# Two-layer modulated transformer with attention, pooling and product-key experts

A Trainium2 kernel in raw Bass, and a series of changes to it. Each change is traced through the code, then its result is given.

`order_of_units` fixes one list of tensor-engine units, split into class A (banks `bankA`) and class D (banks `bankD`), and the tensor and scalar engines walk that list in the same order. A unit's results are announced by `a_full` or `d_full`, its bank is handed back by `a_free` or `d_free`, and unit n of a class may start once unit n-2 of that class has been freed. The sync engine streams weight chunks into the two halves of `wch` and loads the `ADA_LATER` slices into `adaw`, a view of `sq`. The vector engine applies modulation, norms, softmax normalisation, pooling and top-k routing, while the scalar engine does the activations and most bank copies. The experts run in loops of `Fori` over weights that are split into a high and a low part, ordered by counting semaphores.

## The inputs

The reference program's inputs, by name, type and shape:

~~~text
x_prompt: float32 [1, 128, 1024]
x_sample: float32 [1, 512, 1024]
cache_k: float32 [1, 1, 128, 2, 128]
cache_v: float32 [1, 1, 128, 2, 128]
c: float32 [1, 1024]
c_ctx: float32 [1024]
ada_w: float32 [2, 1024, 6144]
ada_b: float32 [2, 6144]
norm_mix_g: float32 [2, 1024]
norm_ffn_g: float32 [2, 1024]
final_norm_g: float32 [1024]
attn_w_qkv: float32 [1, 1024, 1536]
attn_q_norm_g: float32 [1, 128]
attn_k_norm_g: float32 [1, 128]
attn_w_o: float32 [1, 1024, 1024]
pool_w: float32 [1, 4, 256, 256]
pool_scale: float32 [1, 1024]
peer_wq: float32 [2, 1024, 2048]
peer_keys: float32 [2, 8, 2, 128, 128]
peer_u: float32 [2, 16384, 1024]
peer_v: float32 [2, 16384, 1024]
~~~

## The kernel

This version passes the check below. Parts that the changes do not touch are left out, as marked.

~~~python
from contextlib import ExitStack
import numpy as np
import concourse.bass as bass
from concourse import mybir
ALU = mybir.AluOpType
ACT = mybir.ActivationFunctionType
AX = mybir.AxisListType
F32 = mybir.dt.float32
U32 = mybir.dt.uint32
P = 128
D = 1024
K = D // P
DEPTH = 2
TS, TP = 512, 128
T = TS + TP
TILES = T // P
SEGS = ((0, TS), (TS, T))
NH, NKV, HD = 8, 2, 128
KT = (P + TS) // P
SCALE = HD ** -0.5
EPS = 1e-6
WINDOWS = (2, 4, 8, 16)
PH, NKEY, TOPK = 8, 128, 16
HP = 2 * PH
NE = NKEY * NKEY
CH = 512
NADA = 6 * D // CH
NMIX = 2 * D // CH
PAD = 8
PW = PAD + TS + 2 * PAD + TP + PAD
PSEG = ((PAD, PAD + TS), (3 * PAD + TS, 3 * PAD + T))
LOWEST = -3.0e38
RING = 4
ROWS = 8
ITERS = P // ROWS
GROUP = 4
GROUPS = NKEY // GROUP
ST = TS // P
TB = 64
HOT = 4
SLOTS = 4
TILE_ORDER = (TILES - 1,) + tuple(range(ST))
F32R = mybir.dt.float32r
O_C = 0
O_B = O_C + 2 * K
O_G = O_B + DEPTH * 6 * K
O_H = O_G + 5 * K
O_PS = O_H + 2
N_SMALL = O_PS + K
C_ID, C_ONE, C_ROT, C_IO, C_SEL = 0, P, 2 * P, 3 * P, 4 * P
N_CONST = 4 * P + 2
CG = 4
CW = P // CG
ADA_FIRST = [(0, j) for j in range(NMIX)]
ADA_MID = [(0, j) for j in range(NMIX, 5 * D // CH)]
ADA_LATER = [(0, j) for j in range(5 * D // CH, NADA)] + [(1, j) for j in range(NADA)]
def order_of_units():
    def ada(some, i):
        return ([(("ada",) + some[i], "A")] if i < len(some) else []) + ([(("adat",) + some[i - 1], "A")] if i else [])
    o = []
    for i in range(NMIX + 1):
        o += ada(ADA_FIRST, i)
    o += [(("norm", 0), "A")]
    for s in range(NH + NKV + 2):
        if s < NH + NKV:
            o.append((("proj", s), "A"))
        if 1 <= s < NH + NKV + 1:
            o.append((("hsum", s - 1), "A"))
        if s >= 2:
            o.append((("rot", s - 2), "D"))
    o += [(("v", t), "A") for t in range(TILES)]
    n_att = NH * TILES
    for n in range(n_att + 3):
        if n < n_att:
            o.append((("score", n), "A"))
        if n % 6 < 2 and n // 6 < len(ADA_MID):
            o.append((("adat" if n % 6 else "ada",) + ADA_MID[n // 6], "A"))
        if 2 <= n < n_att + 2:
            o.append((("pt", n - 2), "D"))
        if n >= 3 and (n - 3) % TILES == TILES - 1:
            o.append((("pv", (n - 3) // TILES), "A"))
    o += [(("wo", m), "D") for m in range(K)]
    for L in range(DEPTH):
        if L:
            o += [(("norm", 2), "A")]
            o += [(("pool", m), "D") for m in range(K)]
        o += [(("norm", 2 * L + 1), "A")]
        for c in range(HP):
            o.append((("wq", L, c), "A"))
            if L == 0 and c:
                o += ada(ADA_LATER, c - 1)
        o += [(("htok", L), "A"), (("ob", L), "D")]
    o += [(("norm", 4), "A")]
    return o
def build(nc, ins, outs):
    xT_d, small_d, const_d, trig_d, inv_d, ck_d, cv_d, ada_d, qkv_d, wo_d, pw_d, wq_d, keys_d, u_d, v_d, uT_d = ins
    y_d, nk_d, nv_d = outs
    ORDER = order_of_units()
    A, Dn = {}, {}
    for name, cls in ORDER:
        table = A if cls == "A" else Dn
        table[name] = len(table)
    chunks = [(("ada",) + a, ("ada",) + a) for a in ADA_FIRST]
    chunks += [(("qkv", 0), ("proj", 3)), (("qkv", 1), ("proj", 7)), (("qkv", 2), ("v", TILES - 1))]
    chunks += [(("ada",) + a, ("ada",) + a) for a in ADA_MID]
    chunks += [(("wo", 0), ("wo", 3)), (("wo", 1), ("wo", 7))]
    chunks += [(("wq", 0, i), ("wq", 0, 4 * i + 3)) for i in range(4)]
    chunks += [(("pool",), ("pool", K - 1))]
    chunks += [(("wq", 1, i), ("wq", 1, 4 * i + 3)) for i in range(4)]
    CN = {c[0]: n for n, c in enumerate(chunks)}
    with ExitStack() as ctx:
        def sb(name, shape, dt=F32, where=None):
            return (where or ctx).enter_context(nc.sbuf_tensor(name, shape, dt))
        def sem(name):
            return ctx.enter_context(nc.semaphore(name))
        bankA = [ctx.enter_context(nc.psum_tensor(f"bankA{i}", [P, 1024], F32)) for i in range(2)]
        bankD = [ctx.enter_context(nc.psum_tensor(f"bankD{i}", [P, 1024], F32)) for i in range(2)]
        gates_d = nc.dram_tensor("gates_scratch", [TS // TB, P, NKEY, TB], F32).ap()
        xT = sb("xT", [P, K, T])
        hT = sb("hT", [P, K, T])
        small = sb("small", [P, N_SMALL])
        const = sb("const", [P, N_CONST])
        epsb = sb("epsb", [P, 1])
        cs = sb("cs", [P, K, CW])
        mod = sb("mod", [P, DEPTH, 6, K, 2])
        amod = sb("amod", [P, DEPTH, 2, K, 2])
        idx = sb("idx", [P, P], U32)
        gate = sb("gate", [P, P])
        aval = sb("aval", [P, P])
        actg = sb("actg", [P, P])
        a8 = sb("a8", [P, ROWS])
        idxc = sb("idxc", [P, 2, RING], U32)
        ident = const[:, C_ID:C_ID + P]
        ones = const[:, C_ONE:C_ONE + P]
        rotp = const[:, C_ROT:C_ROT + P]
        iota = const[:, C_IO:C_IO + P]
        fold = const[:, C_SEL:C_SEL + 2]
        with ExitStack() as front:
            std = sb("std", [P, T], where=front)
            keys = sb("keys", [P, HP, NKEY], where=front)
            adar = sb("adar", [P, 2, CH], where=front)
            with ExitStack() as att:
                trig = sb("trig", [P, 2, TS], where=att)
                kA = sb("kA", [P, NKV, KT * P], where=att)
                kP = sb("kP", [P, NKV, P], where=att)
                vA = sb("vA", [P, KT, NKV * HD], where=att)
                vP = sb("vP", [P, NKV * HD], where=att)
# ... lines 148 to 155 left out
                with ExitStack() as wide:
                    qT = sb("qT", [P, HP, T], where=wide)
                    wch = sb("wch", [P, 2, K * CH], where=wide)
                    sq = sb("sq", [P, K, T], where=wide)
                with ExitStack() as gb:
                    pickT = sb("pickT", [P, 3, P], where=gb)
                    hot = sb("hot", [P, SLOTS, 2, HOT, P], where=gb)
                    gbuf = sb("gbuf", [P, 2, NKEY, TB], where=gb)
            QT, OT = qT[:, 0:NH, :], qT[:, NH:2 * NH, :]
            adaw = sq[:, :, :].rearrange("p k t -> p (k t)")[:, 0:K * CH]
            PT = sq[:, :, :].rearrange("p k t -> p (k t)").rearrange("p (b j q) -> p b j q", b=2, j=KT)
            with ExitStack() as rt:
                sc = sb("sc", [P, 2, TILES, NKEY], where=rt)
                sc2 = sb("sc2", [P, 2, TILES, NKEY], where=rt)
                cand = sb("cand", [P, TILES, TOPK * TOPK], where=rt)
                cand2 = sb("cand2", [P, TILES, TOPK * TOPK], where=rt)
# ... lines 172 to 208 left out
        chunk_ready = [sem(f"chunk_ready{i}") for i in range(2)]
        row_ready = [sem(f"row_ready{i}") for i in range(RING)]
        a_full = sem("a_full")
        a_free = sem("a_free")
        d_full = sem("d_full")
        d_free = sem("d_free")
        adaw_ready = sem("adaw_ready")
        cond_ready = sem("cond_ready")
        cs_zeroed = sem("cs_zeroed")
        x_ready = sem("x_ready")
        sq_ready = sem("sq_ready")
        scaled = sem("scaled")
        h_ready = sem("h_ready")
        hsq_ready = sem("hsq_ready")
        qn_ready = sem("qn_ready")
# ... lines 224 to 274 left out
        def _(sp):
# ... lines 276 to 285 left out
            def store_gates(L):
                for b in range(TS // TB):
                    n = L * (TS // TB) + b
                    sp.wait_ge(g_out, (n + 1) * (TB // HOT) + 2)
                    sp.dma_start(gates_d[b], gbuf[:, b % 2, :, :]).then_inc(stored[b % 2], 16)
            def expert_loads(L):
                def load_u(q, e, slot):
                    sp.wait_ge(ul_ready, q + 1)
                    sp.dma_start(uraw[:, slot, :], uT_d[L, bass.ds(e, 1)].rearrange("o p n -> (o p) n")).then_inc(uraw_ready[slot], 16)
                def group(g, last=False):
                    for c in range(GROUP):
                        e = g * GROUP + c
                        q = e + L * NKEY
                        sp.wait_ge(vl_ready, q + 1)
                        sp.dma_start(vraw[:, c % 2, :], v_d[L, bass.ds(e * P, P), :] if not last
                                     else v_d[L, e * P:(e + 1) * P, :]).then_inc(vraw_ready[c % 2], 16)
                        if c % 2 == 0:
                            s2 = c // 2
                            sp.wait_ge(wm_ready, q + 2)
                            src = gates_d[:, :, bass.ds(e, 2), :] if not last else gates_d[:, :, e:e + 2, :]
                            sp.dma_start(gp[:, s2, :, :, :].rearrange("p b i t -> p b (i t)"),
                                         src.rearrange("b p i t -> p b (i t)")).then_inc(gp_ready[s2], 16)
                        if not (last and c >= 2):
                            load_u(q + 2, e + 2, c % 2)
                sp.wait_ge(dense_begun, L + 1)
                load_u(L * NKEY, 0, 0)
                load_u(L * NKEY + 1, 1, 1)
                with sp.Fori(0, GROUPS - 1) as g:
                    group(g)
                group(GROUPS - 1, last=True)
            def load_later(i0, i1):
                for i in range(i0, i1):
                    sp.wait_ge(a_full, A[("ada",) + ADA_LATER[i - 1] if i else ("norm", 1)] + 1)
                    L, j = ADA_LATER[i]
                    sp.dma_start(adaw, ada_d[L, j]).then_inc(adaw_ready, 16)
            for i in range(2):
                sp.sem_inc(stored[i], 16)
            sp.dma_start(small[:, :], small_d).then_inc(small_ready, 16)
            for n, (name, last) in enumerate(chunks):
                if name == ("wq", 0, 2):
                    load_later(0, 4)
                if name == ("wq", 0, 3):
                    load_later(4, 8)
                if n >= 2 and name not in (("pool",), ("wq", 1, 0)):
                    u = chunks[n - 2][1]
                    if u in A:
                        sp.wait_ge(a_full, A[u] + 1)
                    else:
                        sp.wait_ge(d_full, Dn[u] + 1)
                src = source(name)
                sp.dma_start(wch[:, n % 2, 0:src.shape[1]], src).then_inc(chunk_ready[n % 2], 16)
                if n == 0:
                    sp.dma_start(const[:, :], const_d).then_inc(in_ready, 16)
                    sp.dma_start(xT[:, :, :], xT_d).then_inc(in_ready, 16)
                    sp.dma_start(trig[:, :, :], trig_d).then_inc(att_in, 16)
# ... lines 341 to 343 left out
                if name == ("wo", 1):
                    sp.wait_ge(rope_done, NH + NKV)
                    sp.dma_start(nk_d, kP[:, :, :]).then_inc(out_done, 16)
                    sp.wait_ge(a_free, A[("v", TILES - 1)] + 1)
                    sp.dma_start(nv_d, vP[:, :]).then_inc(out_done, 16)
                if name == ("wq", 0, 3) or name == ("wq", 1, 3):
                    L = name[1]
                    if L == 0:
                        load_later(8, len(ADA_LATER))
                    store_gates(L)
                    expert_loads(L)
                    if L == 0:
                        sp.wait_ge(d_full, Dn[("ob", 0)] + 1)
                        sp.dma_start(keys[:, :, :], keys_d[1]).then_inc(keys_ready, 16)
                        sp.dma_start(inv[:, :, :], inv_d).then_inc(inv_ready, 16)
# ... lines 359 to 363 left out
        def _(pool):
            pool.sem_inc(hotg_ready, 1)
            for L in range(DEPTH):
# ... lines 367 to 380 left out
                with pool.Fori(1, TILES) as i:
                    pool.wait_ge(pickT_ready, i + L * ST)
                    pool.sem_inc(pool_passed, 1)
                    with pool.Fori(0, P // HOT // SLOTS) as k:
                        for b in range(SLOTS):
                            pool.wait_ge(hot_ready, (i - 1 + L * ST) * (P // HOT) + k * SLOTS + (b + 1))
                            pool.sem_inc(pool_passed, 1)
                            t0 = k * SLOTS * HOT + b * HOT
# ... lines 389 to 407 left out
                                    out=rows[:, j, :], out_offset=None, in_=table.rearrange("l e d -> (l e) d"),
                                    in_offset=bass.IndirectOffsetOnAxis(ap=idxc[:, g, j:j + 1], axis=0),
                                ).then_inc(row_ready[j], 16)
        @block.scalar
        def _(act):
            act.wait_ge(small_ready, 16)
            act.wait_ge(cs_zeroed, 1)
            act.activation(cs[:, :, 0:2], small[:, O_C:O_C + 2 * K].rearrange("p (k c) -> p k c", c=2),
                           ACT.Silu).then_inc(cond_ready, 1)
            def scores(L, c):
                n = L * HP + c
                if n >= 2:
                    act.wait_ge(sc_used, n // 2)
                act.wait_ge(sc_full, n + 1)
                act.copy(sc[:, c % 2, :, :], bankD[c % 2][:, 0:T].rearrange("p (t n) -> p t n", n=NKEY)
                         ).then_inc(sc_copied, 1)
            def route_copies(L):
                act.wait_ge(gexp_in, L + 1)
                act.activation(gt[:, :, :], gt[:, :, :], ACT.Exp).then_inc(gexp_out, 1)
                act.copy(hh[:, :, :], hT[:, :, 0:TS]).then_inc(split_h, 1)
                for i in range(1, TILES):
                    for half in range(2):
# ... lines 430 to 437 left out
            def experts(L):
                def split_u(q, b):
                    act.wait_ge(a_done, q + 1)
                    act.sem_inc(act_passed, 1)
                    act.wait_ge(uraw_ready[b], q * 8 + (16 - 8 * b))
                    act.copy(uh[:, b, :], uraw[:, b, :]).then_inc(uh_ready, 1)
                def group(g, last=False):
                    for c in range(GROUP):
                        q = g * GROUP + (c + L * NKEY)
                        act.wait_ge(out_full, g * K + (L * GROUPS * K + 1))
                        act.sem_inc(act_passed, 1)
                        act.wait_ge(vraw_ready[c % 2], q * 8 + (16 - 8 * (c % 2)))
                        act.copy(vh[:, c, :], vraw[:, c % 2, :]).then_inc(vh_ready, 1)
                        act.wait_ge(wl_ready, q + 1)
                        act.sem_inc(act_passed, 1)
                        act.wait_ge(a_done, q + 3)
                        act.activation(wt[:, c % 2, :], abank[c % 2], ACT.Gelu).then_inc(gelu_ready, 1)
                        act.wait_ge(wm_ready, q + 5)
                        act.copy(wh[:, c, :], wt[:, c % 2, :]).then_inc(wh_ready, 1)
                        if not (last and c >= 2):
                            split_u(q + 2, c % 2)
                split_u(L * NKEY, 0)
                split_u(L * NKEY + 1, 1)
                with act.Fori(0, ITERS) as g:
                    group(g)
                act.wait_ge(u_done, L + 1)
                act.activation(actg[:, :], aval[:, :], ACT.Gelu).then_inc(gelu_done, 1)
                with act.Fori(ITERS, GROUPS - 1) as g:
                    group(g)
                group(GROUPS - 1, last=True)
            act.sem_inc(gelu_ready, 2)
            act.sem_inc(g_out, 2)
            for name, cls in ORDER:
# ... lines 471 to 475 left out
                if kind == "norm":
# ... lines 477 to 480 left out
                    for k in range(K):
                        if i in (1, 3):
                            act.wait_ge(d_free, Dn[("wo", k) if i == 1 else ("pool", k | 1)] + 1)
                        elif i:
                            act.wait_ge(x_ready, (i // 2 - 1) * K + k + 1)
                        act.activation(sq[:, k, :], xT[:, k, :], ACT.Square).then_inc(sq_ready, 1)
                    act.wait_ge(a_full, n + 1)
                    act.activation(std[:, :], bank[:, 0:T], ACT.Sqrt, bias=epsb[:, 0:1],
                                   scale=1.0 / D).then_inc(a_free, 1)
                    if i < 4:
                        L, half = divmod(i, 2)
# ... lines 492 to 500 left out
                if kind == "score":
                    act.wait_ge(negmax_ready, name[1] + 1)
                    if name[1] >= 2:
                        act.wait_ge(d_full, Dn[("pt", name[1] - 2)] + 1)
                if kind == "htok":
                    scores(name[1], HP - 1)
                    route_copies(name[1])
                    act.wait_ge(dense_begun, name[1] + 1)
                act.wait_ge(a_full, n + 1)
                if kind == "ada":
                    act.copy(adar[:, name[2] % 2, :], bank[:, 0:CH]).then_inc(a_free, 1)
                elif kind == "adat":
                    L, j = name[1:]
                    act.copy(mod[:, L, j // 2, 4 * (j % 2):4 * (j % 2) + 4, :],
                             bank[:, 0:8].rearrange("p (m c) -> p m c", c=2)).then_inc(a_free, 1)
                elif kind == "proj":
                    b = name[1] % 2
                    act.activation(hsq[:, b, :], bank[:, 0:T], ACT.Square).then_inc(hsq_ready, 1)
                    act.copy(qraw[:, b, :], bank[:, 0:T]).then_inc(a_free, 1)
                elif kind == "hsum":
                    act.activation(hstd[:, name[1] % 2, :], bank[:, 0:T], ACT.Sqrt, bias=epsb[:, 0:1],
                                   scale=1.0 / HD).then_inc(a_free, 1)
                elif kind == "v":
                    dst = vA[:, 1 + name[1], :] if name[1] < TILES - 1 else vP[:, :]
                    act.copy(dst, bank[:, 0:NKV * HD]).then_inc(a_free, 1)
                elif kind == "score":
                    b = name[1] % 2
                    w = KT * P if name[1] % TILES < TILES - 1 else P
                    act.activation(prob[:, b, 0:w], bank[:, 0:w], ACT.Exp, bias=smx[:, b, 1:2],
                                   scale=SCALE, accum_out=smx[:, b, 2:3]).then_inc(a_free, 1)
                elif kind == "pv":
                    act.copy(OT[:, name[1], :], bank[:, 0:T]).then_inc(a_free, 1)
                elif kind == "wq":
                    act.copy(qT[:, name[2], :], bank[:, 0:T]).then_inc(a_free, 1)
                    if name[2]:
                        scores(name[1], name[2] - 1)
                elif kind == "htok":
                    act.copy(htok[:, :], bank[:, :]).then_inc(a_free, 1)
                    experts(name[1])
        @block.vector
        def _(v):
            steps = [0]
            def then(ins):
                steps[0] += 1
                ins.then_inc(step, 1)
                v.wait_ge(step, steps[0])
            def modulation(L, j0, j1, norms):
                bias = small[:, O_B + L * 6 * K:O_B + (L + 1) * 6 * K].rearrange("p (j k) -> p j k", j=6)
                v.wait_ge(a_free, A[("adat", L, j1 * D // CH - 1)] + 1)
                then(v.tensor_tensor(mod[:, L, j0:j1, :, :], mod[:, L, j0:j1, :, :],
                                     bias[:, j0:j1].unsqueeze(3).to_broadcast([P, j1 - j0, K, 2]), ALU.add))
                for n in norms:
                    g0 = O_G + (2 * L + n) * K
                    then(v.scalar_tensor_tensor(out=amod[:, L, n, :, :], in0=mod[:, L, 3 * n + 1, :, :], scalar=1.0,
                                                in1=small[:, g0:g0 + K].unsqueeze(2).to_broadcast([P, K, 2]),
                                                op0=ALU.add, op1=ALU.mult))
                if L == 1:
                    then(v.tensor_tensor(mod[:, L, 2, :, :], mod[:, L, 2, :, :],
                                         small[:, O_PS:O_PS + K].unsqueeze(2).to_broadcast([P, K, 2]), ALU.mult))
            def norm(i):
                L, n = divmod(i, 2)
                v.wait_ge(a_free, A[("norm", i)] + 1)
                then(v.reciprocal(std[:, :], std[:, :]))
                for k in range(K):
                    for c, (a, b) in enumerate(((0, T),) if i == 4 else SEGS):
                        gain = small[:, O_G + 4 * K + k:O_G + 4 * K + k + 1] if i == 4 else amod[:, L, n, k, c:c + 1]
                        last = v.scalar_tensor_tensor(out=hT[:, k, a:b], in0=xT[:, k, a:b], scalar=gain,
                                                      in1=std[:, a:b], op0=ALU.mult, op1=ALU.mult)
                    last.then_inc(y_ready if i == 4 else scaled, 1)
            def update(name, m, gate_of, ra=0, segs=SEGS):
                n = Dn[name]
                v.wait_ge(d_full, n + 1)
                for a, b in segs:
                    c = 0 if a < TS else 1
                    last = v.scalar_tensor_tensor(out=xT[:, m, a:b], in0=bankD[n % 2][:, a:b],
                                                  scalar=mod[:, gate_of[0], gate_of[1], m, c:c + 1],
                                                  in1=xT[:, m, a:b], op0=ALU.mult, op1=ALU.add)
                last.then_inc(d_free, 1)
            def attention():
                v.wait_ge(att_in, 48)
                def head_norm(s):
                    b = s % 2
                    v.wait_ge(a_free, A[("hsum", s)] + 1)
                    then(v.reciprocal(hstd[:, b, :], hstd[:, b, :]))
                    g = small[:, O_H + (s >= NH):O_H + (s >= NH) + 1]
# ... lines 586 to 606 left out
                def row_max(n):
                    w = KT * P if n % TILES < TILES - 1 else P
                    u = A[("score", n)]
                    if n >= 2:
                        v.wait_ge(prob_ready, n - 1)
                    v.wait_ge(a_full, u + 1)
                    then(v.tensor_reduce(smx[:, n % 2, 0:1], bankA[u % 2][:, 0:w], AX.X, ALU.max))
                    v.tensor_scalar(smx[:, n % 2, 1:2], smx[:, n % 2, 0:1], -SCALE, None, ALU.mult
                                    ).then_inc(negmax_ready, 1)
                def normalise(n):
                    w = KT * P if n % TILES < TILES - 1 else P
                    v.wait_ge(a_free, A[("score", n)] + 1)
                    then(v.reciprocal(smx[:, n % 2, 3:4], smx[:, n % 2, 2:3]))
                    v.tensor_scalar(prob[:, n % 2, 0:w], prob[:, n % 2, 0:w], smx[:, n % 2, 3:4], None, ALU.mult
                                    ).then_inc(prob_ready, 1)
                def keep_transposed(n):
                    h, t = divmod(n, TILES)
                    u = Dn[("pt", n)]
                    if t == 0 and h >= 2:
                        v.wait_ge(a_full, A[("pv", h - 2)] + 1)
                    v.wait_ge(d_full, u + 1)
                    if t < TILES - 1:
                        v.tensor_copy(PT[:, h % 2, :, t * P:(t + 1) * P],
                                      bankD[u % 2][:, 0:KT * P].rearrange("p (j q) -> p j q", q=P)).then_inc(d_free, 1)
                    else:
                        v.tensor_copy(PTp[:, h % 2, :], bankD[u % 2][:, 0:P]).then_inc(d_free, 1)
                for n in range(NH * TILES + 2):
                    if n < NH * TILES:
                        row_max(n)
                    if 1 <= n <= NH * TILES:
                        normalise(n - 1)
                    if n >= 2:
                        keep_transposed(n - 2)
                modulation(0, 2, 5, (1,))
                for m in range(K):
                    update(("wo", m), m, (0, 2))
            def pooling():
                v.wait_ge(inv_ready, 16)
                v.wait_ge(h_ready, 3 * K)
                then(v.memset(pad[:, :, :, :], 0.0))
                for j, win in enumerate(WINDOWS):
                    h2 = hT[:, 2 * j:2 * j + 2, :]
                    for c, (a, b) in enumerate(SEGS):
                        last = v.tensor_copy(pad[:, 0, :, PSEG[c][0]:PSEG[c][1]], h2[:, :, a:b])
                    then(last)
                    s, w, src = 1, PW, 0
                    while s < win:
                        w -= s
                        dst = 1 if src != 1 else 2
                        then(v.tensor_tensor(pad[:, dst, :, 0:w], pad[:, src, :, 0:w], pad[:, src, :, s:s + w], ALU.add))
                        s, src = 2 * s, dst
                    for c, (a, b) in enumerate(SEGS):
                        p0 = PSEG[c][0] - win // 2
                        last = v.tensor_tensor(sq[:, 2 * j:2 * j + 2, a:b], pad[:, src, :, p0:p0 + b - a],
                                               inv[:, j, a:b].unsqueeze(1).to_broadcast([P, 2, b - a]), ALU.mult)
                    then(last)
                    v.tensor_tensor(sq[:, 2 * j:2 * j + 2, :], sq[:, 2 * j:2 * j + 2, :], h2, ALU.subtract
                                    ).then_inc(pooled_ready, 1)
                for m in range(K):
                    update(("pool", m), m, (1, 2))
            def routing(L):
# ... lines 668 to 679 left out
                def head(h, first=False):
                    done = [0]
                    def then_h(ins):
                        done[0] += 1
                        ins.then_inc(step, 1)
                        v.wait_ge(step, h * per_head + (base + done[0]))
                        v.sem_inc(dve_passed, 1)
                    sets = [(c, t) for c in range(2) for t in range(TILES)]
                    v.wait_ge(sc_copied, h * 2 + (L * HP + 2))
                    v.sem_inc(dve_passed, 1)
                    for c, t in sets:
# ... lines 691 to 752 left out
                then(v.reciprocal(gsum[:, :], gsum[:, :]))
                v.tensor_tensor(g3, g3, gsum[:, :].unsqueeze(2).to_broadcast([P, TILES * PH, TOPK]), ALU.mult
                                ).then_inc(routed, 1)
                v.wait_ge(routed, L + 1)
                v.tensor_copy(gate[:, :], gt[:, TILES - 1, :])
                i1, i2 = i12[:, TILES - 1, 0, :], i12[:, TILES - 1, 1, :]
                then(v.tensor_scalar(i1, i1, float(L * NKEY), None, ALU.add))
                v.scalar_tensor_tensor(out=idx[:, :], in0=i1, scalar=float(NKEY), in1=i2,
                                       op0=ALU.mult, op1=ALU.add).then_inc(idx_ready, 1)
                v.wait_ge(a_free, A[("htok", L)])
                iotap = bankA[1][:, 0:P]
                then(v.tensor_copy(iotap, iota))
                with v.Fori(1, TILES) as i:
                    v.wait_ge(pickT_full, i + L * ST)
                    v.sem_inc(dve_passed, 1)
                    v.wait_ge(hotg_ready, (i - 1 + L * ST) * (P // HOT) + 1)
                    v.tensor_copy(pickT[:, :, :], bankD[0][:, 0:3 * P].rearrange("p (j t) -> p j t", j=3)
                                  ).then_inc(pickT_ready, 1)
                    v.wait_ge(pickT_ready, i + L * ST)
                    v.sem_inc(dve_passed, 1)
                    with v.Fori(0, P // HOT // SLOTS) as k:
                        for b in range(SLOTS):
                            n = (i - 1 + L * ST) * (P // HOT) + k * SLOTS + b
                            t0 = k * SLOTS * HOT + b * HOT
                            v.wait_ge(g_full, n + 1)
                            v.sem_inc(dve_passed, 1)
                            v.tensor_tensor(
                                hot[:, b, :, :, :],
                                pickT[:, 0:2, bass.ds(t0, HOT)].unsqueeze(3).to_broadcast([P, 2, HOT, P]),
                                iotap.unsqueeze(1).unsqueeze(1).to_broadcast([P, 2, HOT, P]), ALU.is_equal
                            ).then_inc(hot_ready, 1)
                    v.wait_ge(hot_ready, (i + L * ST) * (P // HOT))
                    v.sem_inc(dve_passed, 1)
            def experts(L):
                def split_u(q, b):
                    v.wait_ge(uh_ready, q + 1)
                    v.tensor_tensor(ul[:, b, :], uraw[:, b, :], uh[:, b, :].bitcast(F32), ALU.subtract
                                    ).then_inc(ul_ready, 1)
# ... lines 791 to 802 left out
                def group(g, row, last=False):
                    for c in range(GROUP):
                        q = g * GROUP + (c + L * NKEY)
                        v.wait_ge(gelu_ready, q + 3)
                        v.wait_ge(gp_ready[c // 2], (g + L * GROUPS) * 16 + 16)
                        w3 = wt[:, c % 2, :].rearrange("p (b t) -> p b t", t=TB)
                        v.tensor_tensor(w3, w3, gp[:, c // 2, :, c % 2, :], ALU.mult).then_inc(wm_ready, 1)
                        v.wait_ge(vh_ready, q + 1)
                        v.tensor_tensor(vl[:, c, :], vraw[:, c % 2, :], vh[:, c, :].bitcast(F32), ALU.subtract
                                        ).then_inc(vl_ready, 1)
                        v.wait_ge(wh_ready, q + 1)
                        v.tensor_tensor(wl[:, c, :], wt[:, c % 2, :], wh[:, c, :].bitcast(F32), ALU.subtract
                                        ).then_inc(wl_ready, 1)
                        if not (last and c >= 2):
                            split_u(q + 2, c % 2)
                    for m in range(K):
                        row(g, m)
                        r = g * K + (m + L * GROUPS * K)
                        v.wait_ge(acc_done, r + 1)
                        v.wait_ge(out_full, r + 2)
                        v.tensor_tensor(hT[:, m, 0:TS], obank[m % 4], hT[:, m, 0:TS], ALU.add).then_inc(acc_done, 1)
# ... lines 824 to 826 left out
                v.memset(hT[:, :, 0:TS], 0.0)
                v.wait_ge(g_out, (L + 1) * ST * (P // HOT) + 2)
                for i in range(2):
                    v.wait_ge(stored[i], 16 * ((L + 1) * ST + 1))
                v.sem_inc(dense_begun, 1)
                then(v.memset(acc[:, :, :], 0.0))
                v.wait_ge(a_free, A[("htok", L)] + 1)
                split_u(L * NKEY, 0)
                split_u(L * NKEY + 1, 1)
# ... lines 836 to 866 left out
                                                  op0=ALU.mult, op1=ALU.add)
                    if m == K - 1:
                        last.then_inc(d_free, 1)
                    v.scalar_tensor_tensor(out=xT[:, m, 0:TS], in0=hT[:, m, 0:TS], scalar=mod[:, L, 5, m, 0:1],
                                           in1=xT[:, m, 0:TS], op0=ALU.mult, op1=ALU.add).then_inc(x_ready, 1)
                v.wait_ge(x_ready, (L + 1) * K)
            v.memset(cs[:, :, :], 0.0).then_inc(cs_zeroed, 1)
            then(v.memset(epsb[:, :], EPS))
            v.sem_inc(rows_free, RING)
            v.sem_inc(ul_ready, 2)
            v.sem_inc(vl_ready, 2)
            v.sem_inc(wl_ready, 2)
            v.sem_inc(wm_ready, 4)
            v.sem_inc(acc_done, K)
            v.wait_ge(small_ready, 16)
            v.wait_ge(in_ready, 32)
            modulation(0, 0, 2, (0,))
            norm(0)
            attention()
            norm(1)
            routing(0)
            modulation(0, 5, 6, ())
            modulation(1, 0, 6, (0, 1))
            experts(0)
            norm(2)
            pooling()
            norm(3)
            routing(1)
            experts(1)
            norm(4)
        @block.tensor
        def _(pe):
            def chunk(name, cols=CH):
                n = CN[name]
                pe.wait_ge(chunk_ready[n % 2], 16 * (n // 2 + 1))
                return wch[:, n % 2, :].rearrange("p (k n) -> p k n", n=cols)
            def scores(L, c):
                if c == 0:
                    pe.wait_ge(d_free, Dn[("wo", K - 1) if L == 0 else ("pool", K - 1)] + 1)
                    pe.wait_ge(keys_ready, 16 * (L + 1))
                n = L * HP + c
                if n >= 2:
                    pe.wait_ge(sc_copied, n - 1)
                pe.wait_ge(a_free, A[("wq", L, c)] + 1)
                for t in range(TILES):
                    last = pe.matmul(bankD[c % 2][:, t * P:(t + 1) * P], qT[:, c, t * P:(t + 1) * P], keys[:, c, :],
                                     start=True, stop=True)
                last.then_inc(sc_full, 1)
            def gates(L):
                pe.wait_ge(routed, L + 1)
                pe.wait_ge(sc_copied, HP * (L + 1))
                for i in range(1, TILES):
                    t = TILE_ORDER[i]
# ... lines 920 to 922 left out
                    pe.transpose(bankD[0][:, P:2 * P], i12[:, t, 1, :], ident)
                    pe.transpose(bankD[0][:, 2 * P:3 * P], gt[:, t, :], ident).then_inc(pickT_full, 1)
                    with pe.Fori(0, P // HOT // SLOTS) as k:
                        for b in range(SLOTS):
# ... lines 927 to 933 left out
                            last.then_inc(g_full, 1)
                pe.wait_ge(g_out, (L + 1) * ST * (P // HOT) + 2)
            def experts(L):
                def group(g):
                    for c in range(GROUP):
                        q = g * GROUP + (c + L * NKEY)
                        pe.wait_ge(gelu_ready, q + 1)
                        pe.wait_ge(ul_ready, q + 3)
                        bank = abank[c % 2]
                        for k in range(K):
                            hi, lo = uh[:, c % 2, k * P:(k + 1) * P], ul[:, c % 2, k * P:(k + 1) * P]
                            pe.matmul(bank, hi, hh[:, k, :], start=k == 0, stop=False)
                            pe.matmul(bank, hi, hl[:, k, :], start=False, stop=False)
                            last = pe.matmul(bank, lo, hh[:, k, :], start=False, stop=k == K - 1)
                        last.then_inc(a_done, 1)
                    def out(m, chunks):
                        for c in chunks:
                            hi, lo = vh[:, c, m * P:(m + 1) * P], vl[:, c, m * P:(m + 1) * P]
                            pe.matmul(obank[m % 4], hi, wh[:, c, :], start=c == 0, stop=False)
                            pe.matmul(obank[m % 4], hi, wl[:, c, :], start=False, stop=False)
                            last = pe.matmul(obank[m % 4], lo, wh[:, c, :], start=False, stop=c == GROUP - 1)
                        return last
                    q = g * GROUP + L * NKEY
                    r = g * K + L * GROUPS * K
                    pe.wait_ge(wl_ready, q + (GROUP - 1 + 2))
                    pe.wait_ge(vl_ready, q + (GROUP - 1 + 2))
                    for m in range(2):
                        pe.wait_ge(acc_done, r + (m + 1 + K - 4))
                        out(m, range(GROUP - 1))
                    pe.wait_ge(wl_ready, q + (GROUP + 2))
                    pe.wait_ge(vl_ready, q + (GROUP + 2))
                    for m in range(2):
                        out(m, (GROUP - 1,)).then_inc(out_full, 1)
                    for m in range(2, K):
                        pe.wait_ge(acc_done, r + (m + 1 + K - 4))
                        last = out(m, range(GROUP))
                        if m < K - 1:
                            last.then_inc(out_full, 1)
                    last.then_inc(out_full, 1)
                pe.wait_ge(h_split, L + 1)
                pe.wait_ge(split_h, L + 1)
                with pe.Fori(0, GROUPS) as g:
                    group(g)
                pe.wait_ge(acc_done, (L + 1) * GROUPS * K + K)
# ... lines 978 to 980 left out
            for name, cls in ORDER:
# ... lines 982 to 990 left out
                if n >= 2:
                    pe.wait_ge(a_free if cls == "A" else d_free, n - 1)
                if kind == "ada":
                    L, j = name[1:]
                    if j == 0 and L == 0:
                        pe.wait_ge(cond_ready, 1)
                    if (L, j) in ADA_LATER:
                        pe.wait_ge(adaw_ready, 16 * (ADA_LATER.index((L, j)) + 1))
                        w = adaw.rearrange("p (k n) -> p k n", n=CH)
                    else:
                        w = chunk(name)
                    for k in range(K):
                        g0 = k % CG * CW
                        last = pe.matmul(bank[g0:g0 + CW, 0:CH], cs[:, k, :], w[:, k, :], start=k < CG, stop=k >= K - CG,
                                         tile_position=(0, g0))
                elif kind == "adat":
                    pe.wait_ge(a_free, A[("ada",) + name[1:]] + 1)
                    pe.wait_ge(in_ready, 32)
                    for m in range(CH // P):
                        last = pe.matmul(bank[:, 2 * m:2 * m + 2], adar[:, name[2] % 2, m * P:(m + 1) * P], fold,
                                         start=True, stop=True)
                elif kind == "norm":
                    pe.wait_ge(in_ready, 32)
                    for k in range(K):
                        pe.wait_ge(sq_ready, name[1] * K + k + 1)
                        for a, b in SEGS:
                            last = pe.matmul(bank[:, a:b], ones, sq[:, k, a:b], start=k == 0, stop=k == K - 1)
                elif kind in ("proj", "wq"):
                    c = name[-1]
                    w = chunk(("qkv", c // 4) if kind == "proj" else ("wq", name[1], c // 4))
# ... lines 1021 to 1055 left out
                elif kind == "pv":
                    h = name[1]
                    kv = h // (NH // NKV)
                    pe.wait_ge(d_free, Dn[("pt", h * TILES + TILES - 1)] + 1)
                    pe.wait_ge(a_free, A[("v", TILES - 1)] + 1)
                    for j in range(KT):
                        pe.matmul(bank[:, 0:TS], vA[:, j, kv * HD:(kv + 1) * HD], PT[:, h % 2, j, :],
                                  start=j == 0, stop=j == KT - 1)
                    last = pe.matmul(bank[:, TS:T], vP[:, kv * HD:(kv + 1) * HD], PTp[:, h % 2, :], start=True, stop=True)
                elif kind == "wo":
                    m = name[1]
                    pe.wait_ge(a_free, A[("pv", NH - 1)] + 1)
                    w = chunk(("wo", m // 4))
                    for h in range(NH):
# ... lines 1070 to 1090 left out
def shape_constants():
    const = np.zeros((P, N_CONST), np.float32)
    const[:, C_ID:C_ID + P] = np.eye(P)
    const[:, C_ONE:C_ONE + P] = 1.0
    quarter = HD // 4
    for d in range(HD):
        axis, r = divmod(d, 2 * quarter)
        src = d + quarter if r < quarter else d - quarter
        const[src, C_ROT + d] = -1.0 if r < quarter else 1.0
    const[:, C_IO:C_IO + P] = np.arange(P)
    for g in range(CG):
        for c in range(2):
            const[g * CW + c, C_SEL + c] = 1.0
    grid = 64
    f = np.power(np.float32(10000.0), -np.arange(quarter, dtype=np.float32) / np.float32(quarter)).astype(np.float32)
    t = np.arange(TS)
    ar = (t // grid).astype(np.float32)[None] * f[:, None]
    ac = (t % grid).astype(np.float32)[None] * f[:, None]
    ang = np.concatenate([ar, ar, ac, ac])
# ... lines 1110 to 1117 left out
def kernel(x_prompt, x_sample, cache_k, cache_v, c, c_ctx, ada_w, ada_b, norm_mix_g, norm_ffn_g,
# ... lines 1119 to 1148 left out
    in_aps = [nc.dram_tensor("in_" + n, a.shape, F32, kind="ExternalInput").ap() for n, a in ins.items()]
    out_aps = [nc.dram_tensor("out_" + n, s, F32, kind="ExternalOutput").ap() for n, s in outs.items()]
# ... lines 1151 to 1157 left out
~~~

## The check

Each version is built for the chip and then run in the instruction-level simulator with its race detector on. The run must end, and the outputs must be finite and agree with the reference within bounds. A version can fail by a data race (a PSUM bank conflict among them), a semaphore race, a deadlock, NaN or inf, wrong values, a read of memory that it has not written, or a refusal by the build. The simulator fills memory that was never written with NaN and refuses most reads of bytes that still belong to an earlier tile.

## Change 1, to the kernel above

~~~diff
--- before.py
+++ after.py
@@ -47,10 +47,8 @@
 O_H = O_G + 5 * K
 O_PS = O_H + 2
 N_SMALL = O_PS + K
-C_ID, C_ONE, C_ROT, C_IO, C_SEL = 0, P, 2 * P, 3 * P, 4 * P
-N_CONST = 4 * P + 2
-CG = 4
-CW = P // CG
+C_ID, C_ONE, C_ROT, C_IO = 0, P, 2 * P, 3 * P
+N_CONST = 4 * P
 ADA_FIRST = [(0, j) for j in range(NMIX)]
 ADA_MID = [(0, j) for j in range(NMIX, 5 * D // CH)]
 ADA_LATER = [(0, j) for j in range(5 * D // CH, NADA)] + [(1, j) for j in range(NADA)]
@@ -121,7 +119,7 @@
         small = sb("small", [P, N_SMALL])
         const = sb("const", [P, N_CONST])
         epsb = sb("epsb", [P, 1])
-        cs = sb("cs", [P, K, CW])
+        cs = sb("cs", [P, K, 2])
         mod = sb("mod", [P, DEPTH, 6, K, 2])
         amod = sb("amod", [P, DEPTH, 2, K, 2])
         idx = sb("idx", [P, P], U32)
@@ -134,11 +132,10 @@
         ones = const[:, C_ONE:C_ONE + P]
         rotp = const[:, C_ROT:C_ROT + P]
         iota = const[:, C_IO:C_IO + P]
-        fold = const[:, C_SEL:C_SEL + 2]
         with ExitStack() as front:
             std = sb("std", [P, T], where=front)
             keys = sb("keys", [P, HP, NKEY], where=front)
-            adar = sb("adar", [P, 2, CH], where=front)
+            adar = sb("adar", [2, 2, CH], where=front)
             with ExitStack() as att:
                 trig = sb("trig", [P, 2, TS], where=att)
                 kA = sb("kA", [P, NKV, KT * P], where=att)
@@ -214,7 +211,6 @@
         d_free = sem("d_free")
         adaw_ready = sem("adaw_ready")
         cond_ready = sem("cond_ready")
-        cs_zeroed = sem("cs_zeroed")
         x_ready = sem("x_ready")
         sq_ready = sem("sq_ready")
         scaled = sem("scaled")
@@ -411,8 +407,7 @@
         @block.scalar
         def _(act):
             act.wait_ge(small_ready, 16)
-            act.wait_ge(cs_zeroed, 1)
-            act.activation(cs[:, :, 0:2], small[:, O_C:O_C + 2 * K].rearrange("p (k c) -> p k c", c=2),
+            act.activation(cs[:, :, :].rearrange("p k c -> p (k c)"), small[:, O_C:O_C + 2 * K],
                            ACT.Silu).then_inc(cond_ready, 1)
             def scores(L, c):
                 n = L * HP + c
@@ -508,7 +503,7 @@
                     act.wait_ge(dense_begun, name[1] + 1)
                 act.wait_ge(a_full, n + 1)
                 if kind == "ada":
-                    act.copy(adar[:, name[2] % 2, :], bank[:, 0:CH]).then_inc(a_free, 1)
+                    act.copy(adar[:, name[2] % 2, :], bank[0:2, 0:CH]).then_inc(a_free, 1)
                 elif kind == "adat":
                     L, j = name[1:]
                     act.copy(mod[:, L, j // 2, 4 * (j % 2):4 * (j % 2) + 4, :],
@@ -759,9 +754,6 @@
                 then(v.tensor_scalar(i1, i1, float(L * NKEY), None, ALU.add))
                 v.scalar_tensor_tensor(out=idx[:, :], in0=i1, scalar=float(NKEY), in1=i2,
                                        op0=ALU.mult, op1=ALU.add).then_inc(idx_ready, 1)
-                v.wait_ge(a_free, A[("htok", L)])
-                iotap = bankA[1][:, 0:P]
-                then(v.tensor_copy(iotap, iota))
                 with v.Fori(1, TILES) as i:
                     v.wait_ge(pickT_full, i + L * ST)
                     v.sem_inc(dve_passed, 1)
@@ -779,7 +771,7 @@
                             v.tensor_tensor(
                                 hot[:, b, :, :, :],
                                 pickT[:, 0:2, bass.ds(t0, HOT)].unsqueeze(3).to_broadcast([P, 2, HOT, P]),
-                                iotap.unsqueeze(1).unsqueeze(1).to_broadcast([P, 2, HOT, P]), ALU.is_equal
+                                iota.unsqueeze(1).unsqueeze(1).to_broadcast([P, 2, HOT, P]), ALU.is_equal
                             ).then_inc(hot_ready, 1)
                     v.wait_ge(hot_ready, (i + L * ST) * (P // HOT))
                     v.sem_inc(dve_passed, 1)
@@ -870,7 +862,6 @@
                     v.scalar_tensor_tensor(out=xT[:, m, 0:TS], in0=hT[:, m, 0:TS], scalar=mod[:, L, 5, m, 0:1],
                                            in1=xT[:, m, 0:TS], op0=ALU.mult, op1=ALU.add).then_inc(x_ready, 1)
                 v.wait_ge(x_ready, (L + 1) * K)
-            v.memset(cs[:, :, :], 0.0).then_inc(cs_zeroed, 1)
             then(v.memset(epsb[:, :], EPS))
             v.sem_inc(rows_free, RING)
             v.sem_inc(ul_ready, 2)
@@ -1000,15 +991,13 @@
                     else:
                         w = chunk(name)
                     for k in range(K):
-                        g0 = k % CG * CW
-                        last = pe.matmul(bank[g0:g0 + CW, 0:CH], cs[:, k, :], w[:, k, :], start=k < CG, stop=k >= K - CG,
-                                         tile_position=(0, g0))
+                        last = pe.matmul(bank[0:2, 0:CH], cs[:, k, :], w[:, k, :], start=k == 0, stop=k == K - 1)
                 elif kind == "adat":
                     pe.wait_ge(a_free, A[("ada",) + name[1:]] + 1)
                     pe.wait_ge(in_ready, 32)
                     for m in range(CH // P):
-                        last = pe.matmul(bank[:, 2 * m:2 * m + 2], adar[:, name[2] % 2, m * P:(m + 1) * P], fold,
-                                         start=True, stop=True)
+                        last = pe.transpose(bank[:, 2 * m:2 * m + 2], adar[:, name[2] % 2, m * P:(m + 1) * P],
+                                            ident[0:2, 0:2])
                 elif kind == "norm":
                     pe.wait_ge(in_ready, 32)
                     for k in range(K):
@@ -1098,9 +1087,6 @@
         src = d + quarter if r < quarter else d - quarter
         const[src, C_ROT + d] = -1.0 if r < quarter else 1.0
     const[:, C_IO:C_IO + P] = np.arange(P)
-    for g in range(CG):
-        for c in range(2):
-            const[g * CW + c, C_SEL + c] = 1.0
     grid = 64
     f = np.power(np.float32(10000.0), -np.arange(quarter, dtype=np.float32) / np.float32(quarter)).astype(np.float32)
     t = np.arange(TS)
~~~

The change sums each "ada" unit in two partitions of one bank instead of four column groups, replaces the `fold` matmul by a transpose, and compares `pickT` against `iota` in SBUF instead of a PSUM copy. Two things are to be checked: whether every value of `cs` and `adar` that a matmul or transpose reads has been written, and whether `const` has landed before `iota` is read.

`cs` now has `[P, K, 2]` values, 16 per partition, and the one `ACT.Silu` activation writes all 16 from `small` after `small_ready` 16; the tensor engine awaits `cond_ready` 1 before the first "ada" unit. Eight matmuls write `bank[0:2, 0:CH]`, 512 fp32 columns in one 2 KiB bank, with `start` only at k = 0. The scalar engine copies exactly those two partitions into `adar[:, name[2] % 2, :]`, and the transposes await `a_free` of that "ada" unit. Four transposes of `[2, 128]` fill the eight columns that `bank[:, 0:8]` reads. Every value read has been written.

`const` and `xT` each add 16 to `in_ready`. The vector engine passes `v.wait_ge(in_ready, 32)` before `modulation(0, 0, 2, (0,))`, so before any `routing`. The Trainium skill's page "DMA: Bandwidth & Descriptors" states that the full increment means the data has landed. `iota` is columns 384 to 511 of a 512-column `const`, still inside `N_CONST`. The dropped `a_free` wait guarded only the write to `bankA[1]`, which is gone as well.

Verdict: it passes the check.

Result: the version passed the check.

## Change 2, on top of change 1

~~~diff
--- before.py
+++ after.py
@@ -318,10 +318,6 @@
                 sp.sem_inc(stored[i], 16)
             sp.dma_start(small[:, :], small_d).then_inc(small_ready, 16)
             for n, (name, last) in enumerate(chunks):
-                if name == ("wq", 0, 2):
-                    load_later(0, 4)
-                if name == ("wq", 0, 3):
-                    load_later(4, 8)
                 if n >= 2 and name not in (("pool",), ("wq", 1, 0)):
                     u = chunks[n - 2][1]
                     if u in A:
~~~

The change removes the calls `load_later(0, 4)` and `load_later(4, 8)` from the chunk loop and keeps `load_later(8, len(ADA_LATER))`. Two things are to be checked: whether the `a_full` count that the remaining `load_later` call awaits first can be reached, and whether `adaw` holds the slice of each `ADA_LATER` unit when `adaw_ready` lets the tensor engine read it.

The remaining `load_later(8, len(ADA_LATER))` awaits first `a_full` for `ADA_LATER[7]`, unit `(1, 5)`. In table `A` `("norm", 1)` is at 94, `("wq", 0, 1)` at 96, the first later unit `(0, 10)` at 97 and `(1, 5)` at 117, so the wait is for 118. The call also stands under chunk `("wq", 0, 3)`. The chunk before it, `("wq", 0, 2)`, awaits `a_full` of `("wq", 0, 3)`, position 101, count 102.

Unit `(0, 10)` makes the tensor engine await `adaw_ready` 16, and no transfer into `adaw` has been issued. `a_full` therefore stays at 97. The scalar engine waits for 98, the sync engine for 102, and the only call that raises `adaw_ready` lies behind that wait. The circle is closed.

`adaw` at this point is still the part of `sq` that holds the squares of norm 1. A second fault lies behind the first: the first transfer would bring slice `(1, 6)` under count 16, the count for `(0, 10)`, and six transfers total 96 against 224. The deadlock is met first, since none is issued.

Verdict: it deadlocks.

Result: the version deadlocked.

~~~text
DeadlockException: Deadlock detected!
simulate(): machine quiescent with 43 timeline(s) still parked — deadlock:
  core 0 I-1349: parked on SemWait { wait: SyncWait { sync_type: semaphore, id: 111, ant_name: Some("a_full"), wait_mode: sem_ge_imm, wait_value: Some(98), wait_reg: None }, receive_overhead_ns: 8 }
  core 0 I-1351: parked on DeviceAcquire { device: Engine { engine: Activation, component: WAIT_STAGE }, role: OTHER, parts: DeviceParts { mask: 65535, mode: 0 } }
  core 0 I-1353: parked on DeviceAcquire { device: Engine { engine: Activation, component: WAIT_STAGE }, role: OTHER, parts: DeviceParts { mask: 65535, mode: 0 } }
  core 0 I-1355: parked on DeviceAcquire { device: Engine { engine: Activation, component: WAIT_STAGE }, role: OTHER, parts: DeviceParts { mask: 65535, mode: 0 } }
[cut]
~~~

## Change 3, on top of change 1

~~~diff
--- before.py
+++ after.py
@@ -50,8 +50,7 @@
 C_ID, C_ONE, C_ROT, C_IO = 0, P, 2 * P, 3 * P
 N_CONST = 4 * P
 ADA_FIRST = [(0, j) for j in range(NMIX)]
-ADA_MID = [(0, j) for j in range(NMIX, 5 * D // CH)]
-ADA_LATER = [(0, j) for j in range(5 * D // CH, NADA)] + [(1, j) for j in range(NADA)]
+ADA_LATER = [(0, j) for j in range(NMIX, NADA)] + [(1, j) for j in range(NADA)]
 def order_of_units():
     def ada(some, i):
         return ([(("ada",) + some[i], "A")] if i < len(some) else []) + ([(("adat",) + some[i - 1], "A")] if i else [])
@@ -71,8 +70,8 @@
     for n in range(n_att + 3):
         if n < n_att:
             o.append((("score", n), "A"))
-        if n % 6 < 2 and n // 6 < len(ADA_MID):
-            o.append((("adat" if n % 6 else "ada",) + ADA_MID[n // 6], "A"))
+        if n // 2 < len(ADA_LATER):
+            o.append((("adat" if n % 2 else "ada",) + ADA_LATER[n // 2], "A"))
         if 2 <= n < n_att + 2:
             o.append((("pt", n - 2), "D"))
         if n >= 3 and (n - 3) % TILES == TILES - 1:
@@ -83,10 +82,7 @@
             o += [(("norm", 2), "A")]
             o += [(("pool", m), "D") for m in range(K)]
         o += [(("norm", 2 * L + 1), "A")]
-        for c in range(HP):
-            o.append((("wq", L, c), "A"))
-            if L == 0 and c:
-                o += ada(ADA_LATER, c - 1)
+        o += [(("wq", L, c), "A") for c in range(HP)]
         o += [(("htok", L), "A"), (("ob", L), "D")]
     o += [(("norm", 4), "A")]
     return o
@@ -100,7 +96,7 @@
         table[name] = len(table)
     chunks = [(("ada",) + a, ("ada",) + a) for a in ADA_FIRST]
     chunks += [(("qkv", 0), ("proj", 3)), (("qkv", 1), ("proj", 7)), (("qkv", 2), ("v", TILES - 1))]
-    chunks += [(("ada",) + a, ("ada",) + a) for a in ADA_MID]
+    chunks += [(("ada",) + a, ("ada",) + a) for a in ADA_LATER]
     chunks += [(("wo", 0), ("wo", 3)), (("wo", 1), ("wo", 7))]
     chunks += [(("wq", 0, i), ("wq", 0, 4 * i + 3)) for i in range(4)]
     chunks += [(("pool",), ("pool", K - 1))]
@@ -209,7 +205,6 @@
         a_free = sem("a_free")
         d_full = sem("d_full")
         d_free = sem("d_free")
-        adaw_ready = sem("adaw_ready")
         cond_ready = sem("cond_ready")
         x_ready = sem("x_ready")
         sq_ready = sem("sq_ready")
@@ -309,19 +304,10 @@
                 with sp.Fori(0, GROUPS - 1) as g:
                     group(g)
                 group(GROUPS - 1, last=True)
-            def load_later(i0, i1):
-                for i in range(i0, i1):
-                    sp.wait_ge(a_full, A[("ada",) + ADA_LATER[i - 1] if i else ("norm", 1)] + 1)
-                    L, j = ADA_LATER[i]
-                    sp.dma_start(adaw, ada_d[L, j]).then_inc(adaw_ready, 16)
             for i in range(2):
                 sp.sem_inc(stored[i], 16)
             sp.dma_start(small[:, :], small_d).then_inc(small_ready, 16)
             for n, (name, last) in enumerate(chunks):
-                if name == ("wq", 0, 2):
-                    load_later(0, 4)
-                if name == ("wq", 0, 3):
-                    load_later(4, 8)
                 if n >= 2 and name not in (("pool",), ("wq", 1, 0)):
                     u = chunks[n - 2][1]
                     if u in A:
@@ -344,8 +330,6 @@
                     sp.dma_start(nv_d, vP[:, :]).then_inc(out_done, 16)
                 if name == ("wq", 0, 3) or name == ("wq", 1, 3):
                     L = name[1]
-                    if L == 0:
-                        load_later(8, len(ADA_LATER))
                     store_gates(L)
                     expert_loads(L)
                     if L == 0:
@@ -632,7 +616,7 @@
                         normalise(n - 1)
                     if n >= 2:
                         keep_transposed(n - 2)
-                modulation(0, 2, 5, (1,))
+                modulation(0, 2, 6, (1,))
                 for m in range(K):
                     update(("wo", m), m, (0, 2))
             def pooling():
@@ -874,10 +858,9 @@
             modulation(0, 0, 2, (0,))
             norm(0)
             attention()
+            modulation(1, 0, 6, (0, 1))
             norm(1)
             routing(0)
-            modulation(0, 5, 6, ())
-            modulation(1, 0, 6, (0, 1))
             experts(0)
             norm(2)
             pooling()
@@ -985,11 +968,7 @@
                     L, j = name[1:]
                     if j == 0 and L == 0:
                         pe.wait_ge(cond_ready, 1)
-                    if (L, j) in ADA_LATER:
-                        pe.wait_ge(adaw_ready, 16 * (ADA_LATER.index((L, j)) + 1))
-                        w = adaw.rearrange("p (k n) -> p k n", n=CH)
-                    else:
-                        w = chunk(name)
+                    w = chunk(name)
                     for k in range(K):
                         last = pe.matmul(bank[0:2, 0:CH], cs[:, k, :], w[:, k, :], start=k == 0, stop=k == K - 1)
                 elif kind == "adat":
~~~

The change moves all `ADA_LATER` units into the attention loop, loads their weights through `wch` instead of `adaw`, and calls `modulation` for them earlier. Two things are to be checked: whether the loop over `n` places every "ada" and "adat" unit where its `a_full` and `a_free` waits can be met, and whether each half of `wch` is refilled only after its last reader.

`ADA_LATER` now has 8 + 12 = 20 units. For n = 0 to 39 the loop puts one behind each score: "ada" at even n, its "adat" at the next n. With score n at position s, that unit at s + 1 awaits `a_free` s, which excludes score n. So the tensor engine goes on to `("pt", n - 2)`, whose `d_full` the scalar engine awaits before score n. An "adat" stands two or three positions after its "ada", so its `a_free` wait names a unit already passed in order. `modulation(0, 2, 6, (1,))` awaits "adat" `(0, 11)` at n = 15, and `modulation(1, 0, 6, (0, 1))` awaits `(1, 11)` at n = 39. Both lie before `("norm", 1)`.

The twenty slices are chunks 7 to 26. Chunk n enters half `n % 2` after `a_full` or `d_full` of chunk n - 2's last unit; an "ada" chunk has one reader. Fourteen chunks more is even, so `("pool",)` and `("wq", 1, 0)` keep halves 1 and 0. These two skip the check but follow `sp.wait_ge(d_full, Dn[("ob", 0)] + 1)`, behind every layer-0 "wq" unit. Matmuls complete in program order, as the Trainium skill's page "TensorE: Matmul & The Clock Gate" states.

Verdict: it passes the check.

Result: the version passed the check.
